# A change to a kernel

A Trainium2 kernel in raw Bass. Each change is traced through the code before it is run; then its result is given, and at the end why.

## The inputs

From the reference program:

~~~python
D_MODEL = 1024
BATCH = 1
SEQ = 256
DEPTH = 2
HEAD_DIM = 64
N_Q_HEADS = 8
N_KV_HEADS = 2
GQA_GROUP = N_Q_HEADS // N_KV_HEADS
ATTN_WIDTH = N_Q_HEADS * HEAD_DIM
KV_WIDTH = N_KV_HEADS * HEAD_DIM
N_CONV_GROUPS = 8
CONV_WIDTH = N_CONV_GROUPS * HEAD_DIM
MIX_WIDTH = ATTN_WIDTH + CONV_WIDTH
CONV_K = 3
WINDOW = 128
BLOCK = 128
D_FF = 2816
NORM_EPS = 1e-6
Q_END = ATTN_WIDTH
K_END = Q_END + KV_WIDTH
V_END = K_END + KV_WIDTH
CB_END = V_END + CONV_WIDTH
CC_END = CB_END + CONV_WIDTH
CH_END = CC_END + CONV_WIDTH
IN_WIDTH = CH_END
DEPTH_2 = 1
N_META = 16
GRID_W = 64
EPS = 1e-6
MLA_HEADS = 8
MLA_NOPE = 128
MLA_ROPE = 64
MLA_V = 128
MLA_Q_RANK = 256
MLA_KV_RANK = 256
MLA_WIDTH = MLA_HEADS * MLA_V
ROPE_BASE = 10000.0
Q_BLOCK = 128
NA_HEADS = 16
NA_HEAD_DIM = 64
NA_WIDTH = NA_HEADS * NA_HEAD_DIM
NA_WIN_R = 8
NA_WIN_C = 16
D_INNER = MLA_WIDTH + NA_WIDTH
IN_SIZES = (MLA_Q_RANK, MLA_KV_RANK, MLA_ROPE, MLA_WIDTH, NA_WIDTH, NA_WIDTH, NA_WIDTH, NA_WIDTH)
def setup_inputs(seed=0):
    out = dict(first_inputs(seed))
    for name, value in second_inputs(seed + 1).items():
        if name != "x":
            out[name + "_2"] = value
    return out
def setup_inputs(seed=0):
    import zlib
    import numpy as np
    out = dict(_drawn_inputs(seed))
    spreads = {}
    factors = {'attn_sink': 4.513,
     'norm_w_2': 6.012,
     'q_lat_norm_w_2': 8.0,
     'kv_lat_norm_w_2': 8.0,
     'mla_qn_w_2': 8.0,
     'mla_qpe_w_2': 8.0,
     'mla_kn_w_2': 8.0,
     'mla_kpe_w_2': 8.0,
     'na_q_norm_w_2': 8.0,
     'na_k_norm_w_2': 8.0,
     'na_meta_bias_2': 3.65}
    for name, (base, spread) in spreads.items():
        noise = np.random.default_rng([zlib.crc32(name.encode()), seed]).standard_normal(out[name].shape)
        drawn = base * np.exp(spread * noise) if base else spread * noise
        out[name] = jnp.asarray(drawn.astype(out[name].dtype))
    for name, factor in factors.items():
        out[name] = (out[name] * factor).astype(out[name].dtype)
    return out
~~~

## The kernel

This version passes the check below. Parts that the changes do not touch are left out, as marked.

~~~python
from contextlib import ExitStack
import numpy as np
import concourse.bass as bass
from concourse import mybir
F32 = mybir.dt.float32
F32R = mybir.dt.float32r
ACT = mybir.ActivationFunctionType
ALU = mybir.AluOpType
AX_X = mybir.AxisListType.X
P = 128
D = 1024
KT = D // P
T = 256
META = 16
TM = T + META
# ... lines 16 to 23 left out
MH, MN, MR = 8, 128, 64
NH = 16
GW, WR, WC = 64, 4, 16
QC, KC = 32, 40
HS = TM + 48
KW = KC * WR
NW = META + KW
# ... lines 31 to 33 left out
SLOTS = 4
PRIME = 1
LEAD = SLOTS - 1
# ... lines 37 to 42 left out
def slot_uses(pieces, start=0):
    return [len(range((s - start) % SLOTS, pieces, SLOTS)) for s in range(SLOTS)]
class Phase:
    def __init__(self, pieces, start, before, w8, cols):
        self.pieces, self.start, self.before, self.w8, self.cols = pieces, start, before, w8, cols
# ... lines 48 to 51 left out
def plan_layer():
    phases, before, w8 = {}, [0] * SLOTS, 0
    for name, pieces, start, cols in (
        ("gu1", GU, 0, PT8), ("dn1", DN, 0, PTD), ("qkv", QKV, 0, PT8), ("conv", CONV, 0, PT8),
        ("wout", WOUT, CONV % SLOTS, PT8), ("gu2", GU, 0, PT8), ("dn2", DN, 0, PTD),
    ):
        phases[name] = Phase(pieces, start, list(before), w8, cols)
        before = [b + u for b, u in zip(before, slot_uses(pieces, start))]
        if cols == PT8:
            w8 += pieces
    return phases, before
PHASES, LAYER_USES = plan_layer()
def tile_at(phase, i):
    return ASIDE.get((phase, i), 0)
# ... lines 66 to 70 left out
def mla_outputs():
    outs, piece = [], 0
    for kinds in ([("kv", 0)], [("kv", 1)], [("kpe", 0)], [("ql", 0)], [("ql", 1)], [("gate", 0)],
                  [("uv", t) for t in range(3)], [("kn", h) for h in range(4)], [("gate", 1)],
                  [("kn", h) for h in range(4, 8)], [("gate", 2)], [("uv", 3 + t) for t in range(3)],
                  [("qn", h) for h in range(4)], [("gate", 3)], [("qn", h) for h in range(4, 8)], [("gate", 4)],
                  [("qpe", j) for j in range(MH // 2)], [("gate", 5)], [("gate", 6)], [("gate", 7)]):
# ... lines 78 to 82 left out
    outs = [("naq", j, base + j) for j in range(8)]
# ... lines 84 to 91 left out
TOKENS = {"kv": TM, "kpe": TM, "ql": T, "kn": TM, "qn": T, "qpe": T, "naq": T, "nak": TM, "gate": T}
# ... lines 93 to 98 left out
def build(nc, xT, metaT, w8, wd, small, mats, btab, rope, colmask, metabias, relbias, out):
    with ExitStack() as ctx:
# ... lines 101 to 104 left out
        x = sb("x_res", [P, KT, TM])
# ... lines 106 to 111 left out
        sq = sb("squares", [P, 2, TM])
        h32 = sb("h_32", [P, 4, TM])
        sg = sb("silu_gate", [P, 2, T])
        g32 = sb("gated_32", [P, 2, T])
        lnv = sb("ln_mean", [P, 2, TM])
        acc = lnv[:, 1]
        rs = sb("rstd", [P, 2, TM])
        s_all = sb("scores_sb", [P, 4 * TM])
        pr_all = sb("probs", [P, 4 * TM])
        PT = sb("probs_T", [P, 4, 3 * BLK])
        S, Pr = (a[:, 0:6 * BLK].rearrange("p (s c) -> p s c", s=2) for a in (s_all, pr_all))
        S4, Pr4 = (a[:].rearrange("p (s c) -> p s c", s=4) for a in (s_all, pr_all))
        Sn = s_all[:, 0:4 * NW].rearrange("p (s c) -> p s c", s=4)
# ... lines 125 to 128 left out
        rop = sb("rope_sb", [P, 2, TM])
# ... lines 130 to 155 left out
        with ExitStack() as second:
# ... lines 157 to 160 left out
            kn = k_all[:, 0:8 * TM].rearrange("p (h c) -> p h c", h=8)
            kna = k_all[:].rearrange("p (h c) -> p h c", h=8)
            qn = sb("q_heads", [P, 8, T], F32, second)
            qp = sb("q_rope", [P, MH // 2, T], F32, second)
            V = sb("v_heads", [P, 3, D], F32, second)
            kp = sb("k_rope", [P, TM], F32, second)
            sgate = sb("silu_all", [P, 8, T], F32, second)
            rel_all = sb("rel_bias", [P, 4 * NW], F32, second)
# ... lines 169 to 172 left out
        xm = x[:, :, T:TM]
        msq, hm = (h32[:, i, 0:KT * META].rearrange("p (k c) -> p k c", k=KT) for i in (3, 2))
        hm_hi, hm_lo = (a[:].rearrange("p (k c) -> p k c", k=KT)[:, :, T:TM] for a in (hhi, hlo))
        QL0 = 2 * HS
        KEYS = (0, BLK, TM - BLK)
        latw = {"kv": (0, TM, HS), "ql": (QL0, T, T)}
        bank = [ctx.enter_context(nc.psum_tensor(f"bank{i}", [P, 512], F32)) for i in range(8)]
# ... lines 180 to 214 left out
        pj_done, pj_taken = sem("pj_done"), sem("pj_taken")
        rot_done, rt_done, rope_done = sem("rot_done"), sem("rt_done"), sem("rope_done")
# ... lines 217 to 219 left out
        silu_all = sem("silu_all_done")
        th_done = sem("th_done")
        fill_taken = sem("fill_taken")
        y_done, y_hi, y_lo = sem("y_done"), sem("y_hi_done"), sem("y_lo_done")
        res_done, stored = sem("res_done"), sem("stored")
        block = ctx.enter_context(nc.Block())
        def uses(phase, i, layer, lap=0):
            ph = PHASES[phase]
            return layer * LAYER_USES[ph.slot(i)] + lap + (ph.uses(i) + PRIME)
        def uses0(n):
            return n + PRIME
        def uses2(i):
            return LAYERS * LAYER_USES[i % SLOTS] + i // SLOTS + (1 + PRIME)
        def unit(v0, step, hh):
            return v0 + 2 * step + hh
        U0 = LAYERS * HEADS
        STEPS0 = LAYERS * QT
        def wait_output(eng, outs, n):
            piece = outs[n][2]
            if ends_piece(outs, n):
                eng.wait_ge(w_used[piece % SLOTS], uses2(piece))
            else:
                eng.wait_ge(pj_done, mid_outputs(outs, n))
        def fill_out(m):
            return bank[6 + m % 2][:, 0:T]
# ... lines 245 to 251 stand in the diff
            at = 0 if v % 4 < 2 else NK - NW - EDGE
            return Prn[:, v % 4, at:at + NW]
        def value_tiles(b):
            return ((0, EDGE, 0), (1, P, EDGE)) if b == 0 else ((1, P, 0), (2, EDGE, P))
        C_LOADS = 16 * 6
        @block.sync
        def _(sp):
            for s in raw_full:
                sp.sem_inc(s, 16 * PRIME)
            for p in range(2):
                half = slice(p * KT // 2, (p + 1) * KT // 2)
                sp.dma_start(x[:, half, 0:T], xT[:, half]).then_inc(x_loaded[p], 16)
            def load(src, cols, slot, count):
                sp.wait_ge(lo_ready[slot], count - 1)
                sp.dma_start(raw[:, slot, 0:cols], src).then_inc(raw_full[slot], 16)
            def load_phase(name, l, ffn=None):
                ph = PHASES[name]
                def piece(i, j):
                    src = w8[l * W8_LAYER + (ph.w8 + i) + j * SLOTS] if ffn is None else \
                        wd[l * (2 * DN) + (ffn * DN + i) + j * SLOTS]
                    load(src, ph.cols, ph.slot(i), uses(name, i, l, j))
                if name == "conv":
                    for i, (jj, kind) in enumerate(CONV_ORDER):
                        load(w8[l * W8_LAYER + (ph.w8 + 3 * jj + kind)], ph.cols, ph.slot(i), uses(name, i, l))
                    return
                with sp.Fori(0, ph.pieces // SLOTS) as j:
                    for r in range(SLOTS):
                        piece(r, j)
                for i in range(ph.pieces // SLOTS * SLOTS, ph.pieces):
# ... lines 281 to 297 left out
        def _(pool):
# ... lines 299 to 330 left out
            def meta_normed():
                pool.wait_ge(ms_done, 1)
                pool.tensor_tensor(hm, xm, rs[:, 0, T:TM].unsqueeze(1).broadcast_to([P, KT, META]), ALU.mult)\
# ... lines 334 to 345 left out
            pool.dma_start(x[:, :, T:TM], metaT).then_inc(c_loaded, 16)
# ... lines 347 to 376 left out
            pool.wait_ge(tr_done, U0 + 2 * MH)
            pool.memset(Prn[:, 0:2, NW:EDGE + P], 0.0)
            pool.memset(Prn[:, 2:4, 0:NK - NW - EDGE], 0.0)
# ... lines 380 to 388 left out
            for step in range(NH):
# ... lines 390 to 393 left out
                if step >= 2:
                    pool.wait_ge(nm_done, U0 + 2 * MH + 2 * (step - 1))
# ... lines 396 to 406 left out
        def _(act):
# ... lines 408 to 414 left out
            def split_ahead(name, nxt, l, i, j=0, last=True):
                ph, t = PHASES[name], i + LEAD
                if last and t >= ph.pieces:
                    n, t = PHASES[nxt], t - ph.pieces
# ... lines 419 to 483 left out
            def qkv(l):
                for i in range(LEAD):
                    split_ahead("qkv", "conv", l, i)
                for i in range(QKV - LEAD, QKV):
# ... lines 488 to 510 left out
            def conv(l):
                for i in range(CONV):
                    q, odd = divmod(i, 2)
                    if i == 2:
                        act.wait_ge(vt_done, l + 1)
                        act.activation(lnv[:, 0, T:TM], bank[OUT][:, T:TM], ACT.Ln, scale=1.0 / D, bias=EPS)\
# ... lines 517 to 520 left out
                        act.activation(rs[:, 0, T:TM], lnv[:, 0, T:TM], ACT.Exp, scale=-0.5).then_inc(ms_done, 1)
# ... lines 522 to 561 left out
                wout(l, l * 3 + 2)
                late_rstd(l * 3 + 2)
                gate_up("gu2", "dn2", l, 1)
                down("dn2", "gu1", l, l * 3 + 3)
            final_norm()
            def split2(piece):
                if piece < SECOND:
                    split(piece % SLOTS, PT8, uses2(piece))
            def gate_tanh(j, b):
                if 2 <= j < 8:
                    act.wait_ge(silu_all, j - 1)
                elif j >= 10:
                    act.wait_ge(fill_taken, j - 9)
                act.activation(sg[:, j % 2], b, ACT.Tanh, scale=0.5).then_inc(th_done, 1)
            def y_high(y):
                act.wait_ge(y_done, y + 1)
                act.activation(yhi[:, y * T:(y + 1) * T], g32[:, y % 2], ACT.Copy).then_inc(y_hi, 1)
            def nav_copy(outs, i):
                j = outs[i][1]
                if j >= 2:
                    act.wait_ge(nav_turned, j - 1)
                wait_output(act, outs, i)
                b, dst = bank[out_bank(outs, i)], PT[:, j % 2]
                act.activation(dst[:, META:META + T].rearrange("p (c r) -> p r c", r=WR),
                               b[:, 0:T].rearrange("p (r c) -> p r c", r=WR), ACT.Copy)
                act.activation(dst[:, 0:NK].rearrange("p (a m) -> p a m", m=META)[:, 0:NK // META:NK // META - 1],
# ... lines 588 to 594 stand in the diff
                        nav_copy(outs, n - LAG)
                    if n in st["normed"]:
                        m = st["normed"][n]
                        wait_output(act, outs, n)
                        if m >= 2:
                            act.wait_ge(sq_used[m % 2], m // 2)
                        square(m % 2, bank[n % 4][:, 0:TOKENS[outs[n][0]]])
                    g = st["done_at"].get(n - LAG - 1)
                    if g is not None and outs[st["groups"][g][0]][0] in latw:
                        for i in st["groups"][g]:
                            kind, k, _ = outs[i]
                            c = st["latent"][i]
                            act.wait_ge(pj_taken, st["n0"] + i + 1)
                            off, wid, step = latw[kind]
                            act.activation(yhi[:, off + k * step:off + k * step + wid], h32[:, c, 0:wid],
                                           ACT.Copy).then_inc(h_hi, 1)
                    i = n - LAG
                    g = st["done_at"].get(i)
                    if g is not None:
                        members = st["groups"][g]
                        kind = outs[members[0]][0]
                        m = st["normed"][members[-1]]
                        act.wait_ge(sq_used[m % 2], m // 2 + 1)
                        if g - st["g0"] >= 2:
                            act.wait_ge(pj_taken, st["n0"] + st["groups"][g - 2][-1] + 1)
                        rstd(bank[6 + g % 2][:, 0:TOKENS[kind]], g % 2, NORM_WIDTH[kind], TOKENS[kind], 8 + g + 1)
                    for piece in pieces[1:]:
                        split2(piece + LEAD)
            def probs_T(v0, step, cols):
                for hh in range(2):
                    v = unit(v0, step, hh)
                    act.wait_ge(tr_done, U0 + v + 1)
                    act.activation(PT[:, v % 4, 0:cols], bank[4 + hh][:, 0:cols], ACT.Copy).then_inc(pt_done, 1)
            def attention(v0, steps, mla):
                for i in range(steps + 3):
                    if not mla and 2 <= i < steps + 2:
                        probs_T(v0, i - 2, 2 * BLK)
                    if i < steps:
                        for hh in range(2):
                            v = unit(v0, i, hh)
                            act.wait_ge(nm_done, U0 + v + 1)
                            src = score_bank(i, hh, True) if mla else Sn[:, v % 4]
                            dst = Pr4[:, v % 4] if mla else probs_window(v)
                            act.activation(dst, src, ACT.Exp, bias=nm[:, v % 32:v % 32 + 1],
                                           scale=1.0 if mla else -1.0, accum_out=sums[:, v % 32:v % 32 + 1])\
# ... lines 640 to 645 stand in the diff
                        split2(FILL0 + i + LEAD)
                    if not mla and i < 8:
                        act.wait_ge(w_used[(FILL0 + i) % SLOTS], uses2(FILL0 + i))
                        gate_tanh(8 + i, fill_out(i))
                    p = (i - 3) // 2
                    if i >= 3 and i % 2:
                        for y in (2 * p, 2 * p + 1) if mla else (8 + p,):
                            y_high(y)
            projections(MLA, ST_MLA)
            act.preload_act_table_set("exp_and_others")
            attention(0, MH, True)
            act.preload_act_table_set("natural_log_exp_and_others")
            projections(NA, ST_NA)
            act.preload_act_table_set("exp_and_others")
            attention(2 * MH, NH, False)
            for piece in range(FILL0 + FILL, SECOND):
                split2(piece + LEAD)
        @block.vector
        def _(dve):
            for s in (*lo_ready, *gate_scaled, *up_scaled, *g_mul, *x_ready, cc_done, u_done, m_done):
                dve.sem_inc(s, PRIME)
            def split(slot, cols, count, at=0):
                dve.wait_ge(hi_ready[slot], count)
                dve.tensor_tensor(wlo[:, slot, at:at + cols], raw[:, slot, 0:cols],
                                  whi[:, slot, at:at + cols].bitcast(F32), ALU.subtract).then_inc(lo_ready[slot], 1)
            def split_ahead(name, nxt, l, i, j=0, last=True):
                ph, t = PHASES[name], i + LEAD
                if last and t >= ph.pieces:
                    n, t = PHASES[nxt], t - ph.pieces
# ... lines 675 to 746 left out
            def qkv(l):
# ... lines 748 to 750 left out
                for i in range(QKV):
# ... lines 752 to 757 left out
                    if i < LEAD:
# ... lines 759 to 878 left out
            dve.wait_ge(second_set, 1)
            def split2(piece):
                if piece < SECOND:
                    split(piece % SLOTS, PT8, uses2(piece))
            def normed_dst(kind, k, c):
                if kind in latw:
                    return h32[:, c, 0:TOKENS[kind]]
                if kind in ("kpe", "qpe"):
                    return S[:, c % 2, 0:TOKENS[kind]]
                return {"kn": kn, "qn": qn}[kind][:, k, :]
            def silu(count, j, gate, taken):
                dve.wait_ge(th_done, count + 1)
                dve.scalar_tensor_tensor(out=sgate[:, j], in0=sg[:, count % 2], scalar=1.0, in1=gate,
                                         op0=ALU.add, op1=ALU.mult).then_inc(taken, 1)
            def y_product(y, o):
                if y >= 2:
                    dve.wait_ge(y_lo, y - 1)
                dst, gate = g32[:, y % 2], sgate[:, y % 8]
                if y >= 8:
                    o = o.rearrange("p (c r) -> p r c", r=WR)
                    dst, gate = (a.rearrange("p (r c) -> p r c", r=WR) for a in (dst, gate))
                dve.scalar_tensor_tensor(out=dst, in0=o, scalar=0.5, in1=gate,
                                         op0=ALU.mult, op1=ALU.mult).then_inc(y_done, 1)
            def y_low(y):
                dve.wait_ge(y_hi, y + 1)
                dve.tensor_tensor(ylo[:, y * T:(y + 1) * T], g32[:, y % 2],
# ... lines 905 to 911 stand in the diff
                    if i in st["ropes"]:
                        c, nt = st["ropes"][i], TOKENS[outs[i][0]]
                        dst = kp[:] if outs[i][0] == "kpe" else qp[:, outs[i][1], :]
                        dve.wait_ge(rot_done, c + 1)
                        if c > 0:
                            dve.wait_ge(rope_done, c)
                        dve.tensor_tensor(Pr[:, 0, 0:nt], bank[SCORE][:, 0:nt], rop[:, 1, 0:nt], ALU.mult)
                        dve.tensor_tensor(Pr[:, 1, 0:nt], S[:, c % 2, 0:nt], rop[:, 0, 0:nt], ALU.mult)\
                           .then_inc(rt_done, 1)
                        dve.wait_ge(rt_done, c + 1)
                        dve.tensor_tensor(dst, Pr[:, 0, 0:nt], Pr[:, 1, 0:nt], ALU.add).then_inc(rope_done, 1)
                    g = st["done_at"].get(n - LAG - 1)
                    if g is not None and outs[st["groups"][g][0]][0] in latw:
                        for i in st["groups"][g]:
                            kind, k, _ = outs[i]
                            c = st["latent"][i]
                            off, wid, step = latw[kind]
                            dve.wait_ge(h_hi, 8 * KT + c + 1)
                            dve.tensor_tensor(ylo[:, off + k * step:off + k * step + wid], h32[:, c, 0:wid],
                                              yhi[:, off + k * step:off + k * step + wid].bitcast(F32), ALU.subtract)\
                               .then_inc(h_lo, 1)
                    g = st["done_at"].get(n - LAG)
                    if g is not None:
                        dve.wait_ge(rstd_done, 8 + g + 1)
                        for i in st["groups"][g]:
                            kind, k, _ = outs[i]
                            c = st["latent"].get(i, st["ropes"].get(i))
                            if i in st["ropes"] and c >= 2:
                                dve.wait_ge(rope_done, c - 1)
# ... lines 941 to 946 left out
                            elif kind == "nak":
                                meta_out = kna[:, k].rearrange("p (a m) -> p a m", m=META)
                                parts = [(kna[:, k, META:META + T].rearrange("p (c r) -> p r c", r=WR),
                                          *(a[:, 0:T].rearrange("p (r c) -> p r c", r=WR)
                                            for a in (bank[i % 4], rs[:, g % 2]))),
                                         (meta_out[:, 0:NK // META:NK // META - 1],
                                          *(a[:, T:TM].unsqueeze(1).broadcast_to([P, 2, META])
                                            for a in (bank[i % 4], rs[:, g % 2])))]
                            else:
                                parts = [(normed_dst(kind, k, c), bank[i % 4][:, 0:nt], rs[:, g % 2, 0:nt])]
                            for dst, src, rstd in parts:
                                ins = dve.scalar_tensor_tensor(
                                    out=dst, in0=src, scalar=sml[:, gain:gain + 1],
                                    in1=rstd, op0=ALU.mult, op1=ALU.mult)
                            ins.then_inc(pj_taken, 1)
                    i = n - LAG - 2
                    if 0 <= i < len(outs) and outs[i][0] == "nav":
                        j = outs[i][1]
                        dve.wait_ge(nav_turned, j + 1)
                        dve.tensor_copy(V[:, :, j * P:(j + 1) * P],
                                        bank[out_bank(outs, i)][:, 0:3 * P].rearrange("p (t c) -> p t c", t=3))\
                           .then_inc(pj_taken, 1)
                    i = n - LAG
                    if 0 <= i < len(outs):
                        kind, k, _ = outs[i]
                        if kind == "uv":
                            c, tt = divmod(k, 3)
                            wait_output(dve, outs, i)
                            v_out, v_in = V[:, tt, c * 512:(c + 1) * 512], bank[out_bank(outs, i)][:]
                            if tt < 2:
# ... lines 977 to 983 stand in the diff
                        split2(piece + LEAD)
                    if outs is MLA and 8 <= n < 8 + KT:
                        final_x(n - 8)
            def neg_max(v0, step, mla):
                for hh in range(2):
                    v = unit(v0, step, hh)
                    c, scores = v % 32, score_bank(step, hh, mla)
                    dve.wait_ge(sc_done, U0 + v + 1)
                    if mla:
                        dve.tensor_reduce(nm[:, c:c + 1], scores, AX_X, ALU.max, negate=True).then_inc(nm_done, 1)
                    else:
                        i = v - v0
                        dve.wait_ge(rel_ready, i + 1)
                        dve.tensor_tensor_reduce(Sn[:, v % 4], scores, rel[:, i % 4], -1.0, 3.0e38, ALU.add, ALU.min,
                                                 nm[:, c:c + 1]).then_inc(nm_done, 1)
            def normalise(v0, step, mla):
                v = unit(v0, step, 0)
                c = v % 32
                dve.wait_ge(exp_done, U0 + v + 2)
                dve.reciprocal(rec[:, c:c + 2], sums[:, c:c + 2]).then_inc(rec_done, 1)
                dve.wait_ge(rec_done, STEPS0 + v // 2 + 1)
                for hh in range(2):
                    pr = Pr4[:, (v + hh) % 4] if mla else probs_window(v + hh)
                    dve.tensor_scalar(pr, pr, rec[:, c + hh:c + hh + 1], None, ALU.mult).then_inc(pn_done, 1)
            def attention(v0, steps, mla):
# ... lines 1009 to 1018 stand in the diff
                    if not mla and 0 <= m < 8:
                        silu(8 + m, m, fill_out(m), fill_taken)
                    elif not mla and 8 <= m < FILL:
                        piece, o = FILL0 + m, m - 8
                        dve.wait_ge(w_used[piece % SLOTS], uses2(piece))
                        dve.tensor_tensor(x[:, o, 0:T], fill_out(m), x[:, o, 0:T], ALU.add).then_inc(fill_taken, 1)
                    if i >= 4 and i % 2 == 0:
                        p = (i - 4) // 2
                        for y in (2 * p, 2 * p + 1) if mla else (8 + p,):
                            y_low(y)
                    if i >= 3 and i % 2:
                        p = (i - 3) // 2
                        if mla:
                            dve.wait_ge(pv_done, U0 + unit(v0, i - 2, 1) + 1)
                            for hh in range(2):
                                y_product(2 * p + hh, bank[6 + p % 2][:, hh * T:(hh + 1) * T])
                        else:
                            dve.wait_ge(pv_done, U0 + unit(v0, i - 2, 1) + 1)
                            y_product(8 + p, bank[2 + p % 2][:, 0:T])
            projections(MLA, ST_MLA)
            attention(0, MH, True)
            projections(NA, ST_NA)
            attention(2 * MH, NH, False)
            for o in range(8):
                piece = FILL0 + FILL + o
                split2(piece + LEAD)
# ... lines 1045 to 1049 left out
        def _(pe):
# ... lines 1051 to 1166 left out
            def conv(l):
                pe.wait_ge(c_loaded, C_LOADS)
                scores_first(l, 0)
                for i in range(CONV):
# ... lines 1171 to 1183 left out
                    if i == 1:
                        pe.wait_ge(msq_step, 4)
                        pe.matmul(bank[OUT][:, T:TM], ones[:], msq[:, 0], start=True, stop=True)
# ... lines 1187 to 1209 left out
                for o in range(2, KT):
                    slot = PHASES["wout"].slot(o)
                    pe.wait_ge(lo_ready[slot], uses("wout", o, l))
                    pe.wait_ge(x_ready[o % 2], q * 4 + (o // 2 + PRIME - 4))
                    for k in range(KT):
                        mm = product(bank[2 + o % 2][:, 0:T], slot, k, ghi[:, k, :], glo[:, k, :], k == 0, k == KT - 1)
                    mm.then_inc(w_used[slot], 1)
            pe.wait_ge(const_set, 2)
            for l in range(LAYERS):
                gate_up("gu1", l, 0, l * 3)
                down("dn1", l, 0, l * 3 + 1)
                qkv(l, l * 3 + 1)
                conv(l)
                wout(l, l * 3 + 2)
                gate_up("gu2", l, 1, l * 3 + 2)
                down("dn2", l, 1, l * 3 + 3)
            final_sums()
            def begin(piece):
                pe.wait_ge(lo_ready[piece % SLOTS], uses2(piece))
            def turn_values(outs, i):
                j = outs[i][1]
                pe.wait_ge(nav_copied, j + 1)
                for n, at in enumerate((0, EDGE, EDGE + P)):
                    tr = pe.transpose(bank[out_bank(outs, i)][:, n * P:(n + 1) * P], PT[:, j % 2, at:at + P], ident)
                tr.then_inc(nav_turned, 1)
# ... lines 1235 to 1241 stand in the diff
                        begin(1)
                        for i in range(WARM):
                            pe.matmul(bank[2][:, 0:T], whi[:, 0, i % KT * P:(i % KT + 1) * P], ghi[:, i, :],
                                      start=True, stop=True)
                        pe.wait_ge(hm_lo_done, 1)
                        for i in range(KT):
                            pe.wait_ge(h_lo, 7 * KT + i + 1)
                            for a in range(2):
                                mm = product(bank[a][:, 0:TM], a, i, *hcols(i, TM), i == 0, i == KT - 1,
                                             at=tile_at("gu1", a))
                                if i == KT - 1:
                                    mm.then_inc(w_used[a], 1)
                    return
                if kind in ("kpe", "ql", "naq", "nak", "gate"):
                    begin(piece)
                    for i in range(KT):
                        mm = product(o[:, 0:TOKENS[kind]], slot, i, *hcols(i, TOKENS[kind]), i == 0, i == KT - 1,
                                     at=tile_at("gu1", 2) if piece == 2 else 0)
                elif kind in ("kn", "qn", "qpe"):
                    src, wid, step = latw["kv" if kind == "kn" else "ql"]
                    if k % 4 == 0:
                        begin(piece)
                    if k == 0:
                        pe.wait_ge(h_lo, 8 * KT + (2 if kind == "kn" else 4))
                    for i in range(2):
# ... lines 1267 to 1281 left out
                else:
                    f = k % 4
                    def values(kp_, ft):
                        s = (piece - 3 + kp_) % SLOTS
                        b = bank[out_bank(outs, n - f + ft)][:, 0:TM]
                        for i in range(2):
                            at = i * 512 + ft * P
                            wh, wl = whi[:, s, at:at + P], wlo[:, s, at:at + P]
                            xh, xl = hcols(2 * kp_ + i, TM)
                            pe.matmul(b, wh, xh, start=kp_ + i == 0, stop=False)
                            pe.matmul(b, wh, xl, start=False, stop=False)
                            mm = pe.matmul(b, wl, xh, start=False, stop=kp_ == 3 and i == 1)
                        return mm
                    if f == 0:
                        for kp_ in range(3):
                            begin(piece - 3 + kp_)
                            for ft in range(4):
                                if kp_ == 0 and k == 0 and ft == 3:
                                    pe.wait_ge(pj_taken, st_n0 + n - 2)
                                mm = values(kp_, ft)
                            mm.then_inc(w_used[(piece - 3 + kp_) % SLOTS], 1)
                        begin(piece)
                    mm = values(3, f)
                mm.then_inc(w_used[slot] if last else pj_done, 1)
            def sums_of(outs, st, n):
                g = st["done_at"].get(n)
                if g is not None:
                    kind = outs[st["groups"][g][0]][0]
                    lhs = ones64 if NORM_WIDTH[kind] == 64 else ones[:]
                    if g - st["g0"] >= 2:
                        pe.wait_ge(rstd_done, 8 + g - 1)
                    for a, i in enumerate(st["groups"][g]):
                        m = st["normed"][i]
                        sum_squares(m % 2, 28 + m // 2 + 1, a == 0, i == st["groups"][g][-1], TOKENS[kind],
# ... lines 1316 to 1322 stand in the diff
                    if outs is NA and 0 <= n - LAG - 1 < len(outs) and outs[n - LAG - 1][0] == "nav":
                        turn_values(outs, n - LAG - 1)
                    if outs is NA and n == LAG:
                        pe.wait_ge(y_done, 8)
                    sums_of(outs, st, n - LAG)
                    i = n - LAG - 1
                    if i in st["ropes"]:
                        c, nt = st["ropes"][i], TOKENS[outs[i][0]]
                        pe.wait_ge(pj_taken, st["n0"] + i + 1)
                        if c >= 1:
                            pe.wait_ge(rt_done, c)
                        pe.matmul(bank[SCORE][:, 0:nt], rot, S[:, c % 2, 0:nt], start=True, stop=True)\
# ... lines 1335 to 1340 stand in the diff
                        if step >= 2:
                            pe.wait_ge(exp_done, U0 + v - 3)
                        pe.matmul(o, qn[:, 2 * p + hh, tok], kn[:, 2 * p + hh, :], start=True, stop=False)
                    else:
                        if step >= 1:
                            pe.wait_ge(nm_done, U0 + v - 1)
                        r = slice(hh * HD, (hh + 1) * HD)
                        pe.matmul(o, qn[r, p, tok], kna[r, p, key_window(step % 2)], start=True, stop=True)\
                          .then_inc(sc_done, 1)
                for hh in range(2) if mla else ():
                    r, o = slice(hh * MR, (hh + 1) * MR), score_bank(step, hh, True)
                    pe.matmul(o, qp[r, p, tok], kp[r, :], start=False, stop=True).then_inc(sc_done, 1)
            def transposes(v0, step, mla):
                for hh in range(2):
                    v = unit(v0, step, hh)
                    pe.wait_ge(pn_done, U0 + v + 1)
                    if step >= 1:
                        pe.wait_ge(pt_done, U0 + v - 1 + PRIME)
                    for n, c in enumerate(KEYS if mla else (0, EDGE if step % 2 == 0 else P)):
                        src = Pr4[:, v % 4, c:c + BLK] if mla else Prn[:, v % 4, c:c + BLK]
                        tr = pe.transpose(bank[4 + hh][:, n * BLK:(n + 1) * BLK], src, ident)
                    tr.then_inc(tr_done, 1)
            def values_of(v0, step, mla):
                p, t = step // 2, step % 2
                if t == 0 and p >= 2:
                    pe.wait_ge(y_done, 2 * p - 2 if mla else 8 + p - 1)
                def value(n, hh):
                    v, h = unit(v0, step, hh), 2 * p + hh
# ... lines 1369 to 1377 left out
                    if last:
                        mm.then_inc(pv_done, 1)
                if mla:
                    for hh in range(2):
                        pe.wait_ge(pt_done, U0 + unit(v0, step, hh) + (1 + PRIME))
                        for n in range(3):
                            value(n, hh)
                else:
                    pe.wait_ge(pt_done, U0 + unit(v0, step, 1) + (1 + PRIME))
                    if step == 0:
                        pe.wait_ge(pj_taken, len(MLA) + len(NA))
                    for n in range(2):
                        for hh in range(2):
                            value(n, hh)
            def fill(m):
                piece = FILL0 + m
                begin(piece)
                if m >= 2:
                    pe.wait_ge(fill_taken, m - 1)
                else:
                    pe.wait_ge(pj_taken, len(MLA) + 23 + m)
                if m == 8:
                    pe.wait_ge(y_lo, 8)
                for k in range(KT):
                    xh, xl = hcols(k) if m < 8 else (yhi[:, k * T:(k + 1) * T], ylo[:, k * T:(k + 1) * T])
                    mm = product(fill_out(m), piece % SLOTS, k, xh, xl, k == 0, k == KT - 1)
# ... lines 1404 to 1416 stand in the diff
                    y = slice((y0 + k) * T, (y0 + k + 1) * T)
# ... lines 1418 to 1425 stand in the diff
            attention(2 * MH, NH, False)
            for piece in (FILL0 + FILL, FILL0 + FILL + 1):
                begin(piece)
            pe.wait_ge(fill_taken, FILL)
            for k in range(KT):
                pe.wait_ge(y_lo, 8 + k + 1)
                for o in range(2):
                    slot, y = (FILL0 + FILL + o) % SLOTS, slice((8 + k) * T, (9 + k) * T)
                    mm = product(bank[o][:, 0:T], slot, k, yhi[:, y], ylo[:, y], k == 0, k == KT - 1)
                    if k == KT - 1:
                        mm.then_inc(w_used[slot], 1)
            for o in range(2, 8):
                piece = FILL0 + FILL + o
                begin(piece)
                if o >= 4:
                    pe.wait_ge(res_done, o - 3)
                y_tiles(bank[o % 4][:, 0:T], piece % SLOTS, 8)
def out_bank(outs, n):
    return (4, 5, 0, 1, 2, 3, 6, 7)[outs[n][1]] if outs[n][0] == "nav" else n % 4
def ends_piece(outs, n):
    return n + 1 == len(outs) or outs[n + 1][2] != outs[n][2]
def mid_outputs(outs, n):
    before = 0 if outs is MLA else sum(not ends_piece(MLA, i) for i in range(len(MLA)))
    return before + sum(not ends_piece(outs, i) for i in range(n + 1))
def structure(outs, n0, g0, m0, base):
    st = {"n0": n0, "g0": g0, "groups": {}, "done_at": {}, "normed": {}, "latent": {}, "ropes": {}, "pieces": {}}
    g, seen = g0, base
    for n, (kind, k, piece) in enumerate(outs):
        st["pieces"][n] = list(range(seen, piece + 1)) if kind != "nav" else [piece - 3 + k % 4]
        seen = piece + 1
        if kind in NORM_WIDTH:
            st["normed"][n] = m0 + len(st["normed"])
            if kind in ("kv", "ql"):
                st["latent"][n] = len(st["latent"])
            if kind in ("kpe", "qpe"):
                st["ropes"][n] = len(st["ropes"])
            st["groups"].setdefault(g, []).append(n)
            if kind not in ("kv", "ql") or k == 1:
                st["done_at"][n] = g
# ... lines 1465 to 1470 stand in the diff
def tiles(w):
    k, n = w.shape
    return w.reshape(k // P, P, n // P, P).transpose(0, 2, 1, 3)
def by_output(w):
    t = tiles(w)
    kt, nt = t.shape[:2]
    t = t.transpose(1, 0, 2, 3).reshape(nt * (kt // 8), 8, P, P)
    return t.transpose(0, 2, 1, 3).reshape(-1, P, PT8)
def short_k(w):
    t = tiles(w).transpose(1, 0, 2, 3)
    return t.reshape(-1, 8, P, P).transpose(0, 2, 1, 3).reshape(-1, P, PT8)
def by_columns(w):
    k, n = w.shape
    t = w.reshape(k // (2 * P), 2, P, n // 512, 512).transpose(3, 0, 2, 1, 4)
    return t.reshape(-1, P, PT8)
def kernel(**inputs):
    import concourse.bacc as bacc
    from concourse.bass_utils import run_bass_kernel_spmd
    a = {k: np.asarray(v) for k, v in inputs.items()}
    heads = np.arange(HEADS).reshape(2, QT).T.reshape(-1)
    hcol = (heads[:, None] * HD + np.arange(HD)[None]).reshape(-1)
    pieces, downs = [], []
    for l in range(LAYERS):
        def ffn(name):
            g, up = by_output(a[name + "_wg"][l]), by_output(a[name + "_wu"][l])
            pieces.append(np.stack([g, up], 1).reshape(-1, P, PT8))
# ... lines 1497 to 1503 left out
        pieces.append(by_output(qkv))
        pieces.append(np.stack([by_output(cc), by_output(ch), by_output(cb)], 1).reshape(-1, P, PT8))
        wo = a["w_out"][l]
        pieces.append(by_output(np.concatenate([wo[0:attn][hcol], wo[attn:]], 0)))
# ... lines 1508 to 1511 left out
    ukv = a["w_ukv_2"][0].reshape(256, MH, 2, P)
    uq = a["w_uq_2"][0].reshape(256, MH, MN + MR)
    kinds = {"kv": by_output(kvlat), "kpe": by_output(np.concatenate([kpe, kpe], 1)), "ql": by_output(qlat),
             "kn": short_k(ukv[:, :, 0].reshape(256, -1)), "uv": by_columns(ukv[:, :, 1].reshape(256, -1)),
             "qn": short_k(uq[:, :, 0:MN].reshape(256, -1)), "qpe": short_k(uq[:, :, MN:].reshape(256, -1)),
             "gate": by_output(gmla)}
    taken = dict.fromkeys(kinds, 0)
    for n, (kind, _, _) in enumerate(MLA):
        if ends_piece(MLA, n):
            pieces.append(kinds[kind][taken[kind]:taken[kind] + 1])
            taken[kind] += 1
    wo2 = by_output(a["w_out_2"][0])
    pieces += [by_output(naq), by_output(nak), by_columns(nav), by_output(gna), wo2[0::2], wo2[1::2]]
    w8, wd = np.concatenate(pieces, 0), np.concatenate(downs, 0)
# ... lines 1526 to 1547 left out
    pos = np.concatenate([np.arange(META, TM), np.arange(META)]).astype(f)
# ... lines 1549 to 1573 left out
~~~

## The check

Each version is built for the chip and then run in the instruction-level simulator with its race detector on. The run must end, and the outputs must be finite and agree with the reference within bounds. A version can fail by a data race, a semaphore race, a deadlock, NaN or inf, wrong values, a read of memory that it has not written, or a refusal by the build. The simulator fills memory that was never written with NaN and refuses most reads of bytes that still belong to an earlier tile. The race detector takes semaphore waits and drains, with what follows from them, as order. Queue order serves between TensorE's matmuls and transposes, except in the row-tile case below; on another engine it does not order a compute instruction's write after an earlier compute instruction's read, whatever the distance. It also counts as data races, when nothing orders them, two engines on one PSUM bank and 32-partition quadrant, reads included; two matmuls from different row tiles of one tiling mode into one bank and quadrant; and two Pool instructions in which different Q7 cores both read or both write the same 16 partitions, the cores being counted from each operand's start partition. A wait on an engine's compute instruction covers its earlier compute instructions. Most reads of SBUF or PSUM bytes last written under another tensor's name are refused, padding included.

## Change 1, to the kernel above

~~~diff
--- before.py
+++ after.py
@@ -245,7 +245,7 @@
         def conv_bank(jj, kind):
             return bank[2 if (jj, kind) == (CT - 2, 2) else (2, 3, 0)[kind]][:, 0:T]
         def score_bank(step, hh, mla):
-            return bank[2 * (step % 2) + hh][:, 0:TM] if mla else bank[hh][:, 0:NW]
+            return bank[2 * ((step + 1) % 2) + hh][:, 0:TM] if mla else bank[hh][:, 0:NW]
         def key_window(b):
             return slice(0, NW) if b == 0 else slice(NK - NW, NK)
         def probs_window(v):
@@ -588,7 +588,7 @@
                                b[:, T:TM].unsqueeze(1).broadcast_to([P, 2, META]), ACT.Copy).then_inc(nav_copied, 1)
             def projections(outs, st):
                 for n in range(len(outs) + 4):
-                    pieces = st["pieces"].get(n, [])
+                    pieces = st["pieces"].get(n, []) if (outs, n) != (MLA, LAST_GATE) else []
                     for piece in pieces[0:1]:
                         split2(piece + LEAD)
                     if 0 <= n - LAG < len(outs) and outs[n - LAG][0] == "nav":
@@ -640,6 +640,8 @@
                                .then_inc(exp_done, 1)
                     if mla and i < steps:
                         gate_tanh(i, sgate[:, i])
+                    if mla and i == 1:
+                        split2(MLA[LAST_GATE][2] + LEAD)
                     if mla and 1 <= i <= steps:
                         probs_T(v0, i - 1, 3 * BLK)
                     if not mla and i < FILL:
@@ -905,7 +907,7 @@
                                   yhi[:, y * T:(y + 1) * T].bitcast(F32), ALU.subtract).then_inc(y_lo, 1)
             def projections(outs, st):
                 for n in range(len(outs) + LAG + 3):
-                    pieces = st["pieces"].get(n, [])
+                    pieces = st["pieces"].get(n, []) if (outs, n) != (MLA, LAST_GATE) else []
                     for piece in pieces[0:1]:
                         split2(piece + LEAD)
                     i = n - LAG - 2
@@ -977,7 +979,7 @@
                                 dve.tensor_copy(v_out, v_in).then_inc(pj_taken, 1)
                             else:
                                 dve.tensor_scalar(v_out, v_in, vmask[:], None, ALU.mult).then_inc(pj_taken, 1)
-                        if kind == "gate":
+                        if kind == "gate" and i != LAST_GATE:
                             wait_output(dve, outs, i)
                             dve.tensor_copy(sgate[:, k], bank[i % 4][:, 0:T]).then_inc(pj_taken, 1)
                     for piece in pieces[1:]:
@@ -1009,10 +1011,15 @@
                 for i in range(steps + 3):
                     if 1 <= i <= steps:
                         normalise(v0, i - 1, mla)
+                    if mla and i == 1:
+                        wait_output(dve, MLA, LAST_GATE)
+                        dve.tensor_copy(sgate[:, MLA[LAST_GATE][1]], bank[0][:, 0:T]).then_inc(pj_taken, 1)
                     if i < steps:
                         neg_max(v0, i, mla)
                     if mla and i < steps:
                         silu(i, i, sgate[:, i], silu_all)
+                    if mla and i == 1:
+                        split2(MLA[LAST_GATE][2] + LEAD)
                     if not mla and 1 <= i <= FILL:
                         split2(FILL0 + i - 1 + LEAD)
                     m = i - 1
@@ -1235,7 +1242,7 @@
             def run(outs, n, st_n0):
                 kind, k, piece = outs[n]
                 slot, last = piece % SLOTS, ends_piece(outs, n)
-                o = bank[n % 4]
+                o = bank[n % 4] if outs is NA or n != LAST_GATE else bank[0]
                 if kind == "kv":
                     if k == 0:
                         begin(0)
@@ -1316,7 +1323,7 @@
                                     6 + g % 2, lhs)
             def projections(outs, st):
                 for n in range(len(outs) + LAG + 2):
-                    if n < len(outs):
+                    if n < len(outs) and (outs is NA or n != LAST_GATE):
                         if n >= 4:
                             pe.wait_ge(pj_taken, st["n0"] + min(n - 3, 16 if outs is NA else n))
                         run(outs, n, st["n0"])
@@ -1335,6 +1342,10 @@
                           .then_inc(rot_done, 1)
             def scores(v0, step, mla):
                 p, tok = step // 2, slice(step % 2 * P, (step % 2 + 1) * P)
+                if mla:
+                    pe.wait_ge(rope_done, 2 + p)
+                    if step < 2:
+                        pe.wait_ge(pj_taken, len(MLA) if step else QPE_LAST + 1)
                 for hh in range(2):
                     v, o = unit(v0, step, hh), score_bank(step, hh, mla)
                     if mla:
@@ -1404,13 +1415,16 @@
                 mm.then_inc(w_used[piece % SLOTS], 1)
             def attention(v0, steps, mla):
                 for i in range(steps + 2):
+                    if mla and i == 1:
+                        run(MLA, LAST_GATE, 0)
+                        transposes(v0, 0, mla)
                     if i < steps:
                         scores(v0, i, mla)
                         if not mla:
                             fill(i)
                     if i >= 2:
                         values_of(v0, i - 2, mla)
-                    if 1 <= i <= steps:
+                    if (2 if mla else 1) <= i <= steps:
                         transposes(v0, i - 1, mla)
             def y_tiles(o, slot, y0):
                 for k in range(KT):
@@ -1418,8 +1432,6 @@
                     mm = product(o, slot, k, yhi[:, y], ylo[:, y], k == 0, k == KT - 1)
                 mm.then_inc(w_used[slot], 1)
             projections(MLA, ST_MLA)
-            pe.wait_ge(rope_done, 1 + MH // 2)
-            pe.wait_ge(pj_taken, len(MLA))
             attention(0, MH, True)
             projections(NA, ST_NA)
             pe.wait_ge(pj_taken, len(MLA) + 20)
@@ -1465,6 +1477,8 @@
                 g += 1
     return st
 MLA, NA = mla_outputs(), na_outputs()
+LAST_GATE = len(MLA) - 1
+QPE_LAST = LAST_GATE - 3
 ST_MLA = structure(MLA, 0, 0, 0, 0)
 ST_NA = structure(NA, len(MLA), len(ST_MLA["groups"]), len(ST_MLA["normed"]), MLA_PIECES)
 MLA_SCALE = float(np.float32((MN + MR) ** -0.5))
~~~

### Trace

1. The hunks in order.
- `score_bank`: MLA steps swap bank pairs, so even steps use 2,3 and odd steps 0,1.
- ACT `projections`: the pieces of output `LAST_GATE` are dropped, and its `split2` moves to attention i == 1, after `gate_tanh(1)`.
- DVE `projections`: the same drop, and the copy of that gate to `sgate` is dropped. Both move into attention i == 1.
- PE `run`: `LAST_GATE` goes to bank[0]. PE `projections` skips it.
- PE `scores`: new waits `rope_done` 2 + p, and for steps 0 and 1 `pj_taken` QPE_LAST + 1 or len(MLA).
- PE `attention`: at i == 1 it runs the gate, then `transposes(0)`, then `scores(1)`.
- Before PE attention the waits `rope_done` 1 + MH // 2 and `pj_taken` len(MLA) are removed.
- Constants `LAST_GATE` and `QPE_LAST` are added.

2. Indices from `mla_outputs`: kv 0,1; kpe 2; ql 3,4; gate0 5; uv 6-8; kn 9-12; gate1 13; kn 14-17; gate2 18; uv 19-21; qn 22-25; gate3 26; qn 27-30; gate4 31; qpe 32-35; gate5 36; gate6 37; gate7 38. The length is 39, so `LAST_GATE` = 38 and `QPE_LAST` = 35, which is indeed the last qpe. Pieces: qpe is 16, gate5 17, gate6 18, gate7 19 (slot 3). This assumes one piece per inner list, as the packing in `kernel` suggests.

3. Banks left by the projections through `n % 4`: output 34 in bank 2, 35 in bank 3, 36 in bank 0, 37 in bank 1. Gate7 formerly used bank 2 (38 % 4).

4. Do the scores of step 0 overwrite banks that are still being read? They go to banks 2,3, last read by DVE for outputs 34 and 35. DVE takes outputs in index order, so `pj_taken` 36 means that outputs 0 to 35 are taken. The wait `QPE_LAST + 1` = 36 closes this.

5. Are the operands of scores ready? qn and kn come before count 36. `kp` is rope c = 0 and `qp[:, p]` is c = 1 + p, whose add raises `rope_done` to 2 + p. Steps 0 and 1 wait for 2, steps 6 and 7 for 5. The removed wait for 5 is covered per head pair.

6. Do the scores of step 1 meet an open bank? They use banks 0 and 1 and wait for `pj_taken` 39. That covers gate6 (38th, bank 1) and gate7 (39th, bank 0). Closed. Step 2 goes to banks 2,3 after `exp_done` U0 + v - 3: v - v0 = 4 gives 1 and 5 gives 2, the two units of step 0. The swap leaves reuse distance two.

7. Can the new order at i == 1 deadlock? PE: scores(0), gate7, transposes(0), scores(1). DVE: neg_max(0), silu(0), normalise(0), wait for `w_used[3]` of piece 19, copy, neg_max(1). ACT: exp(0), tanh(0), then exp(1). Gate7 needs only `begin(19)`. Its DVE split was issued at loop n = 32, where piece 16 + LEAD = 19, so nothing later is needed. transposes(0) needs `pn_done` from normalise(0), which precedes the DVE wait on gate7. scores(1) needs the copy, which needs gate7. No cycle.

8. Do the moved splits stay matched? Piece 19 + LEAD = 22, slot 2. The previous user is piece 18 (gate6), finished on PE before attention. ACT splits 22 at i == 1 and DVE at its own i == 1, and both precede piece 23 in NA. Each side has one split, in the same slot order.

9. Is `sgate[:, 7]` written in time? The DVE copy stands at i == 1, while `gate_tanh(7)` on ACT waits for `nm_done` of step 7 earlier in that trip. That reduction follows the copy on DVE, so the wait covers it. `silu(7)` is later still. Gate7 reads `hcols`, not yhi. Closed.

10. Who last read bank 0 before gate7 writes it? DVE copied gate5 with `dve.tensor_copy(sgate[:, k], bank[i % 4][:, 0:T])`, i = 36, bank 0, raising `pj_taken` to 37. The question is whether PE has seen 37 when it issues gate7. For n = 37 the projection loop waited for n - 3 = 34. The guard for n = 38 is skipped and would only have waited for 35. scores(0) waits for 36, and the wait for 39 comes in scores(1), after gate7.

11. Does another wait cover the gate5 copy indirectly? DVE makes that copy at the end of its loop n = 36 + LAG.
- `begin(19)` waits on a DVE split from loop 32. Too early.
- The last rope matmul on PE (i = 35, c = 4) waits for `pj_taken` 36 and `rt_done` 4. The DVE rope with c = 3 is output 34, taken under `i = n - LAG - 2` at n = 36 + LAG. It stands near the top of that trip, before the gate copy at the bottom. It misses by a few instructions.
- `rope_done` 2 in scores(0) is output 32, from loop 34 + LAG.
- The last `sums_of` waits on ACT for group g - 2's rstd and for the squares of output 35. By the printed ACT code neither waits on the gate5 copy.
- `transposes(0)` waits for `pn_done`, which would cover it, but stands after `run(MLA, LAST_GATE, 0)`. `run` for kind gate has only `begin(piece)` before its matmuls.
No chain reaches count 37.

12. Effect: PE may pass `rt_done` 4, do the rope matmul and scores(0), and start gate7 in bank 0 while DVE has not copied gate5. Both span all 128 partitions of bank 0, columns 0 to 255. The Trainium skill's PSUM page says a TensorE write and a VectorE read in one bank and quadrant at once raise `PSUM_COLLISION`, with wrong data for the reader. For the detector it is an unordered write after read.

13. Weighing: the score banks, rope waits, splits, sgate and the cross-engine cycle all close. The write of gate7 into bank 0 lacks a wait for the 37th take, on every schedule as far as ordering goes. Wrong values would be a possible consequence but depend on timing. The forecast is a data race on bank 0 between the PE product of gate7 and the DVE copy of gate5.

Verdict before the run: it fails with a data race (chance of passing: 7 in 100).

### Result

The version failed with a data race.

~~~text
PsumBankConflict: PSUM bank conflict (core 0): PE WRITE(bank0) and the earlier DVE READ(bank0) both use PSUM bank 0, partitions 0-31, and nothing orders them: the earlier instruction is DVE instruction #1092 and engine PE is only synchronized with DVE instructions through #1090.
Prior Instruction I-4086 : DVE TensorCopy wait:S[w_used1]>=80 out=[dt.float32@silu_all_set+1280:[[2048, 128], [1, 256]]] in=[dt.float32@bank0_set:[[512, 128], [1, 256]]]  update:S[pj_taken]++1
Current Instruction I-8404 :  PE Matmult wait:S[lo_ready3]>=78 out=[dt.float32@bank0_set:[[512, 128], [1, 256]]] in=[dt.float32r@h_hi_set:[[2560, 128], [1, 256]], dt.float32r@w_hi_set+4224:[[5632, 128], [1, 128]]] start_tensor_calc=True stop_tensor_calc=False tile_size=(128, 128) tile_position=(0, 0) 
Prior Instruction Traceback:
  File
~~~

## Trying a fix

Steps 10 and 11 found this fault. The current PE Matmult, waiting on lo_ready3, is gate7; the prior TensorCopy I-4086, DVE #1092, is the gate5 copy that raises pj_taken to 37. PE knows DVE only through #1090. A wait for 37 is missing before gate7.

~~~diff
--- before.py
+++ after.py
@@ -1417,4 +1417,5 @@
                 for i in range(steps + 2):
                     if mla and i == 1:
+                        pe.wait_ge(pj_taken, LAST_GATE - 1)
                         run(MLA, LAST_GATE, 0)
                         transposes(v0, 0, mla)
~~~

LAST_GATE - 1 is 37, the count after outputs 0 to 36, so the gate5 copy is ordered before gate7 writes bank 0. DVE reaches 38 in its projections without needing gate7, so the wait adds no cycle. Gate6's take stays covered by the wait for 39 in scores(1), and transposes(7) orders the last exps before NA writes bank 0. What remains is a second race in left-out lines; passing is likely. Chance of passing: 88 in 100.

The patched version passed the check.

The pass confirms that the wait for 37 closes the conflict, and that the check finds no second fault behind it; the patched version was not run on a chip. It cures the fault with no more order than needed: only the reuse of bank 0 by gate7 is held back, and the order of step 7 stays. Putting `transposes(v0, 0, mla)` before `run(MLA, LAST_GATE, 0)` would also cover the copy through `pn_done`, but would give up that order.

## Why change 1 failed

Two rules decide: the checker's rule on two engines in one bank and quadrant with nothing ordering them, and the Trainium skill's PSUM page, which reports `PSUM_COLLISION` and wrong reader data when such accesses overlap. A chip has no order here either, so gate 5 could be corrupted; not run there. Before the change this gate used bank 2 (38 % 4), and the loop's wait for 35 covered output 34, that bank's last user.

The trace in hindsight. The forecast was right, by the real cause. Step 10 decided it, by setting the 37th take against the counts for which PE had waited. Step 11 then ruled out indirect cover.

The deciding steps 10 and 11 hold. Step 2 took one piece per inner list from partly omitted code, and the message's slots agree. Step 9's remark on `hcols` and yhi rested on left-out lines. The patched version leaves the score banks, the moved splits and the order of step 7 as they were, so the check accepts them.

To carry over. When an output moves to another PSUM bank or out of the loop that guarded it, find the last access of each other engine to that bank and compute the count that its completion gives. Check that the writer waits, before its first matmul, for that count or for something ordered after that access.
